# A change to a kernel

A Trainium2 kernel in Tile. Each change is traced through the code before it is run; then its result is given, and at the end why.

## The inputs

From the reference program:

~~~python
D_MODEL = 1024
BATCH = 1
SEQ = 256
DEPTH = 2
N_HEADS = 16
HEAD_DIM = D_MODEL // N_HEADS
ROPE_DIM = HEAD_DIM // 4
ROPE_THETA = 500000.0
ATTN_SCALE = HEAD_DIM ** -0.5
DILATED_PAIRS = ((128, 1), (512, 4), (2048, 16))
N_DIL = len(DILATED_PAIRS)
BAND_BLOCK = 128
MOBA_BLOCK = 256
MOBA_TOPK = 3
MOBA_QCHUNK = 128
D_FF = 2816
CONV_WIDTH = 3
RMS_EPS = 1e-6
N_LAYERS_A = (DEPTH + 1) // 2
N_LAYERS_B = DEPTH // 2
kernel_name = "hybrid_dilated_moba_convffn"
_drawn_inputs = setup_inputs
def setup_inputs(seed: int = 0) -> dict:
    key = jax.random.key(seed)
    ks = jax.random.split(key, 16)
    hd_all = N_HEADS * HEAD_DIM
    def w(k, shape, fan_in):
        return jax.random.normal(k, shape, jnp.float32) * fan_in ** -0.5
    def gain(k, shape):
        return 1.0 + 0.1 * jax.random.normal(k, shape, jnp.float32)
    return {
        'x': jax.random.normal(ks[0], (BATCH, SEQ, D_MODEL), jnp.float32),
        'attn_norm': gain(ks[1], (DEPTH, D_MODEL)),
        'a_w_qkv': w(ks[2], (N_LAYERS_A, D_MODEL, 3 * N_DIL * hd_all), D_MODEL),
        'a_q_norm': gain(ks[3], (N_LAYERS_A, N_DIL, HEAD_DIM)),
        'a_k_norm': gain(ks[4], (N_LAYERS_A, N_DIL, HEAD_DIM)),
        'a_w_o': w(ks[5], (N_LAYERS_A, hd_all, D_MODEL), hd_all),
        'b_w_qkv': w(ks[6], (N_LAYERS_B, D_MODEL, 3 * hd_all), D_MODEL),
        'b_q_norm': gain(ks[7], (N_LAYERS_B, HEAD_DIM)),
        'b_k_norm': gain(ks[8], (N_LAYERS_B, HEAD_DIM)),
        'b_w_o': w(ks[9], (N_LAYERS_B, hd_all, D_MODEL), hd_all),
        'ffn_norm': gain(ks[10], (DEPTH, D_MODEL)),
        'ffn_w_up': w(ks[11], (DEPTH, D_MODEL, 2 * D_FF), D_MODEL),
        'ffn_conv_w': w(ks[12], (DEPTH, CONV_WIDTH, 2 * D_FF), CONV_WIDTH),
        'ffn_conv_b': 0.01 * jax.random.normal(ks[13], (DEPTH, 2 * D_FF), jnp.float32),
        'ffn_w_down': w(ks[14], (DEPTH, D_FF, D_MODEL), D_FF),
    }
def setup_inputs(seed=0):
    import zlib
    import numpy as np
    out = dict(_drawn_inputs(seed))
    spreads = {}
    factors = {'a_q_norm': 2.836,
     'a_k_norm': 2.823,
     'b_q_norm': 3.488,
     'b_k_norm': 3.897,
     'ffn_conv_b': 5.261}
    for name, (base, spread) in spreads.items():
        noise = np.random.default_rng([zlib.crc32(name.encode()), seed]).standard_normal(out[name].shape)
        drawn = base * np.exp(spread * noise) if base else spread * noise
        out[name] = __import__('jax').numpy.asarray(drawn.astype(out[name].dtype))
    for name, factor in factors.items():
        out[name] = (out[name] * factor).astype(out[name].dtype)
    return out
~~~

## The kernel

This version passes the check below.

~~~python
from contextlib import ExitStack
import numpy as np
import concourse.bass as bass
import concourse.tile as tile
from concourse import mybir
from concourse.masks import make_identity
from concourse._compat import with_exitstack
F32 = mybir.dt.float32
F32R = mybir.dt.float32r
I32 = mybir.dt.int32
AF = mybir.ActivationFunctionType
ALU = mybir.AluOpType
AX = mybir.AxisListType
P = 128
D = 1024
S = 256
NH = 16
HD = 64
NG = 3
DFF = 2816
NFB = DFF // P
PK = 8 + 128 + 128 + 2 * 8 * NFB
EPS = 1e-6
HS = 4
SW = HS * HD
NSEC = NH // HS
NEG = -1.0e30
PAIRS = ((128, 1), (512, 4), (2048, 16))
RAW, WB, QB, TB, AHEAD = 6, 8, 5, 6, 5
WARM, GN = 9, 16
LATE = 12
PUMPS = (0, 0, 0, 1, 1, 1, 1, 1, 1, 1, 1)
WIDE = 3
PART_TURNS = 80
PART = {"step_C": 0, "step_A": 1, "step_T": 2, "transpose": 3}
PLANS = (14, 24), (14, 20), (16, 24)
LATER = (0, 1), (2, 3)
C_TURN = (34, 30, 33)
V_TURN = {3: (0, 2), 1: (0, 3)}
OUT_UNITS = ((0, 0), (0, 1), (1, 0), (1, 1), (0, 2), (1, 2), (0, 3), (1, 3))
OUT_ORDER = (((1, (0, 0), (0, 1)), (1, (1, 0), (1, 1), (0, 2)), (2, (0, 3)), (0, (1, 2)), (1, (0, 4)), (0, (0, 5)), (0, (0, 6)),
              (0, (0, 7)), (0, (1, 3)), (1, (1, 4)), (1, (1, 5)), (0, (1, 6)), (0, (1, 7))),
             ((1, (0, 0)), (1, (0, 1)), (1, (0, 2)), (1, (0, 3)), (1, (1, 0)), (1, (0, 4)), (1, (0, 5)), (1, (0, 6)), (1, (0, 7)), (1, (1, 1)),
              (1, (1, 2)), (1, (1, 3)), (1, (1, 4)), (1, (1, 5)), (0, (1, 6)), (0, (1, 7))))
def r32(ap):
    return ap.bitcast(F32)
class Stream:
    def __init__(self, nc, pool, srcs):
        self.nc, self.pool, self.srcs = nc, pool, srcs
        self.raw, self.parts = [], []
        self.taken = self.free = self.done = 0
        self.gone = set()
    def load(self, n=RAW):
        while len(self.raw) < min(len(self.srcs), self.done + n):
            src = self.srcs[len(self.raw)]
            t = self.pool.tile(list(src.shape), F32, name="raw", bufs=RAW)
            if len(src.shape) > 3 and src.shape[2] > 1:
                for i in range(src.shape[1]):
                    self.nc.sync.dma_start(t[:, i], src[:, i])
            else:
                self.nc.sync.dma_start(t, src)
            self.raw.append(t)
    def half(self, k):
        i, h = divmod(k, 2)
        raw = self.raw[i]
        if h == 0:
            self.parts.append([self.pool.tile(list(raw.shape), F32R, name=n, bufs=WB) for n in ("whi", "wlo")])
        hi, lo = self.parts[i]
        self.nc.scalar.activation(hi[:, h], raw[:, h], AF.Copy)
        self.nc.vector.tensor_sub(lo[:, h], raw[:, h], r32(hi[:, h]))
        if h == 1:
            self.done += 1
            self.load()
    def start(self, n=1):
        for _ in range(n):
            if len(self.parts) < min(len(self.srcs), self.free + WB):
                raw = self.raw[len(self.parts)]
                hi = self.pool.tile(list(raw.shape), F32R, name="whi", bufs=WB)
                lo = self.pool.tile(list(raw.shape), F32R, name="wlo", bufs=WB)
                self.nc.scalar.activation(hi, raw, AF.Copy)
                self.parts.append((hi, lo))
    def finish(self, n=WB, end=None):
        while self.done < (len(self.parts) if end is None else end) and n > 0:
            n -= 1
            hi, lo = self.parts[self.done]
            self.nc.vector.tensor_sub(lo, self.raw[self.done], r32(hi))
            self.done += 1
            self.load()
    def pump(self, n=1):
        self.start(n)
        self.finish()
    def take(self, n):
        while len(self.parts) < self.taken + n:
            k = len(self.parts)
            self.pump()
            assert len(self.parts) > k
        self.taken += n
        self.finish(self.taken - self.done)
        return [(i, *self.parts[i]) for i in range(self.taken - n, self.taken)]
    def release(self, *units):
        self.gone.update(u[0] for u in units)
        while self.free in self.gone:
            self.free += 1
@with_exitstack
def trunk_kernel(ctx, tc, x, a_w_qkv, a_w_o, b_w_qkv, b_w_o, ffn_norm, ffn_w_up, ffn_w_down, pack, mask_a, mask_b,
                 x_t, out):
    nc = tc.nc
    cp = ctx.enter_context(tc.tile_pool(name="cp", bufs=1))
    wp = ctx.enter_context(tc.tile_pool(name="wp", bufs=1))
    bp = ctx.enter_context(tc.tile_pool(name="bp", bufs=1))
    sp = ctx.enter_context(tc.tile_pool(name="sp", bufs=1))
    ps = ctx.enter_context(tc.tile_pool(name="ps", bufs=1, space=bass.MemoryType.PSUM))
    ctx.enter_context(tc.manual_schedule())
    def qkv_cols(w, k0, nk, c0, n, stride):
        row = w.shape[1]
        return bass.AP(tensor=w.tensor, offset=w.offset + k0 * P * row + c0,
                       ap=[[row, P], [P * row, nk], [stride, n], [1, SW]])
    def qkv_units(w, ng):
        h3 = ng * NH * HD
        for sec in range(NSEC):
            opening = ng == 3 and sec == 0
            if opening:
                yield from (bass.AP(tensor=w.tensor, offset=w.offset + k * P * w.shape[1],
                                    ap=[[w.shape[1], P], [NH * HD, 2], [h3, 2], [1, SW]]) for k in range(8))
            for g in range(2 if opening else 0, ng):
                c0 = g * NH * HD + sec * SW
                yield from (qkv_cols(w, 2 * u, 2, c0, 2, h3) for u in range(4))
            c0 = 2 * h3 + sec * SW
            if ng == 3:
                yield from (qkv_cols(w, 2 * u, 2, c0, 2, NH * HD) for u in range(4))
                c0 += 2 * NH * HD
            if sec in V_TURN[ng]:
                yield from (qkv_cols(w, 2 * u, 2, 2 * h3 + (2 * NH * HD if ng == 3 else 0) + sec // 2 * 2 * SW, 2, SW)
                            for u in range(4))
    def out_units(w):
        wv = w.rearrange("(k p) n -> p k n", p=P)
        for n, u in OUT_UNITS:
            yield wv[:, 2 * u:2 * u + 2, n * 512:(n + 1) * 512]
    NPAIR = NFB // 2
    NT = 3
    DOWNS = {f: (2 * f - 4, 2 * f - 3) for f in range(2, NPAIR - NT + 2)}
    def ffn_units(l):
        wu = ffn_w_up[l].rearrange("(k p) n -> p k n", p=P)
        wd = ffn_w_down[l].rearrange("(b p) n -> p b n", p=P)
        yield from (qkv_cols(ffn_w_up[l], 2 * u, 2, 0, 2, DFF) for u in range(4))
        for f in range(1, NPAIR):
            for j in range(2):
                c0 = j * DFF + f * 2 * P
                yield from (wu[:, 4 * h:4 * h + 4, c0:c0 + 2 * P] for h in range(2))
            yield from (wd[:, b, :] for b in DOWNS.get(f, ()))
        for b in range(NFB - 2 * NT, NFB):
            yield wd[:, b, :]
    ws = Stream(nc, wp, [u for l, (q, ng, o) in enumerate(((a_w_qkv[0], NG, a_w_o[0]), (b_w_qkv[0], 1, b_w_o[0])))
                         for it in (qkv_units(q, ng), out_units(o), ffn_units(l)) for u in it])
    now = [0]
    first, pre, mid, post = {}, {}, {}, {}
    def at(table, dt, fn, *args):
        table.setdefault(now[0] + dt, []).append((fn, args))
    def turn(fn, pump=2, crowded=False):
        t = now[0]
        end = len(ws.parts) if t >= LATE else None
        n = min(pump, 1 if len(ws.parts) - ws.taken >= AHEAD else 2)
        ws.start(min(n, 1) if crowded else n)
        for f, a in first.pop(t, ()):
            f(*a)
        if crowded:
            ws.start(n - 1)
        ws.finish(1, end)
        for f, a in pre.pop(t, ()):
            f(*a)
        ws.finish(end=end)
        if fn is not None:
            fn()
        late = post.pop(t, [])
        if t < PART_TURNS:
            late.sort(key=lambda fa: PART.get(fa[0].__name__, len(PART)))
        for f, a in late:
            f(*a)
        now[0] += 1
    xg = cp.tile([P, GN + 2 * D], F32, name="xr")
    gn = xg[:, 0:GN].rearrange("p (l k) -> p l k", l=2)
    xr = xg[:, GN:].rearrange("p (c n) -> p c n", c=2)
    x_T = xg[:, GN:].rearrange("p (k t) -> p k t", t=S)
    def warm_table(func):
        nc.scalar.activation(sp.tile([P, 1], F32, name="wt", bufs=1), ones, func)
    def gain_row(l):
        g = cp.tile([P, D], F32, name="gain", bufs=1)
        nc.gpsimd.dma_start(g, ffn_norm[l:l + 1, :].to_broadcast([P, D]))
        return g
    def load_T(k, nk):
        cols = slice(GN + k * S if k else 0, GN + (k + nk) * S)
        nc.sync.dma_start(xg[:, cols], x_t[:, cols])
    load_T(0, 1)
    ident = cp.tile([P, P], F32, name="ident")
    make_identity(nc, ident)
    ones = cp.tile([P, 1], F32, name="ones")
    nc.gpsimd.memset(ones, 1.0)
    mhalf = cp.tile([P, 2 * HS], F32, name="mhalf")
    nc.gpsimd.memset(mhalf, -0.5)
    for k in range(1, RAW + 1):
        ws.load(k)
        load_T(k, 1)
    load_T(RAW + 1, 1)
    pk = cp.tile([P, PK], F32, name="pk")
    nc.sync.dma_start(pk[:, 0:264], pack[:, 0:264])
    mA = cp.tile([P, 768], F32, name="mA")
    mB = cp.tile([P, 384], F32, name="mB")
    gcol = pk[:, 0:8].rearrange("p (j g) -> p j g", j=2)
    tabs = [pk[:, 8 + 64 * l:72 + 64 * l].rearrange("p (c j d) -> p c j d", c=2, j=2) for l in range(2)]
    gbf = pk[:, 136:264].rearrange("p (m d) -> p m d", d=16)
    cwT = [pk[:, 264 + l * 176:440 + l * 176] for l in range(2)]
    CG = cp.tile([P, 2, 4, 2, 16], F32, name="CG")
    SG = cp.tile([P, 2, 4, 2, 16], F32, name="SG")
    gqk = cp.tile([P, 4], F32, name="gqk")
    def gain_tables(l, eng):
        tab, m0, m1 = ((tabs[0], 0, 6), (tabs[1], 6, 8))[l]
        for c in range(2):
            n = m1 - m0
            g = gbf[:, m0:m1]
            o = CG[:, c].rearrange("p g j d -> p (g j) d")[:, m0:m1]
            eng.tensor_mul(o, tab[:, c, 0:1, :].to_broadcast([P, n, 16]), g)
            o = SG[:, c].rearrange("p g j d -> p (g j) d")[:, m0:m1]
            eng.tensor_mul(o[:, :, 0:8], tab[:, c, 1:2, 0:8].to_broadcast([P, n, 8]), g[:, :, 8:16])
            eng.tensor_mul(o[:, :, 8:16], tab[:, c, 1:2, 8:16].to_broadcast([P, n, 8]), g[:, :, 0:8])
    def key_gains():
        nc.gpsimd.tensor_mul(gqk, gcol[:, 0, :], gcol[:, 1, :])
        nc.gpsimd.tensor_scalar(gqk, gqk, HD ** -0.5, None, op0=ALU.mult)
        nc.gpsimd.memset(gqk[0:16, :], HD ** -0.5)
        nc.gpsimd.memset(gqk[64:80, :], HD ** -0.5)
    def rsqrt_pool(ssq, scale, eps, keep=None, eng=nc.gpsimd):
        n = ssq.shape[-1]
        v = sp.tile([P, 2 * HS], F32, name="rs_v", bufs=2)[:, 0:n]
        eng.tensor_scalar(v, ssq, scale, eps, op0=ALU.mult, op1=ALU.add)
        y = sp.tile([P, 2 * HS], F32, name="rs_y", bufs=4)[:, 0:n] if keep is None else keep
        nc.gpsimd.tensor_tensor(y, v, mhalf[:, 0:n], op=ALU.pow)
        return y
    class Norm:
        def __init__(self, dst, c):
            self.dst, self.c = dst, c
            self.acc = sp.tile([P, 2], F32, name="nacc", bufs=2)
        def square(self, h):
            junk = sp.tile([P, 512], F32, name="sq", bufs=2)
            nc.scalar.activation(junk, xr[:, self.c, h * 512:(h + 1) * 512], AF.Square,
                                 accum_out=self.acc[:, h:h + 1])
        def flip(self, src, name="acc", bufs=3):
            t = ps.tile([P, 512], F32, name=name, bufs=bufs)
            for k in range(4):
                nc.tensor.transpose(t[:, k * P:(k + 1) * P], src[:, k * P:(k + 1) * P], ident)
            return t
    class FullNorm(Norm):
        def __init__(self, dst, c, gain):
            super().__init__(dst, c)
            self.gain = gain
        def scale(self):
            ssq = sp.tile([P, 1], F32, name="rn_s", bufs=4)
            nc.gpsimd.tensor_add(ssq, self.acc[:, 0:1], self.acc[:, 1:2])
            r = rsqrt_pool(ssq, 1.0 / D, EPS, sp.tile([P, 1], F32, name="rn_r", bufs=4))
            self.xn = []
            for h in range(2):
                xn = bp.tile([P, 512], F32, name="qk", bufs=5)
                sl = slice(h * 512, (h + 1) * 512)
                nc.vector.scalar_tensor_tensor(xn, xr[:, self.c, sl], r, self.gain[:, sl], op0=ALU.mult, op1=ALU.mult)
                self.xn.append(xn)
        def transpose(self, h):
            split_T(self.dst, h * 4, 4, self.c, self.flip(self.xn[h]))
    class LateNorm(Norm):
        def __init__(self, dst, c, gain):
            super().__init__(dst, c)
            self.gain = gain
        def scale(self):
            self.ssq = sp.tile([P, 1], F32, name="rn_s", bufs=4)
            nc.gpsimd.tensor_add(self.ssq, self.acc[:, 0:1], self.acc[:, 1:2])
            self.offset()
            self.factor()
        def offset(self):
            self.eps = sp.tile([P, 1], F32, name="rn_e", bufs=4)
            nc.gpsimd.tensor_scalar(self.eps, self.ssq, EPS / D, EPS * EPS, op0=ALU.mult, op1=ALU.add)
        def factor(self):
            self.r = rsqrt_pool(self.ssq, 1.0 / D, EPS, sp.tile([P, 1], F32, name="rn_r", bufs=4))
        def transpose(self, h):
            xg = bp.tile([P, 512], F32, name="qk", bufs=5)
            t = self.flip(xr[:, self.c, h * 512:(h + 1) * 512], "S", 4)
            g = self.gain[:, h * 4:h * 4 + 4, None].to_broadcast([P, 4, P])
            nc.vector.tensor_mul(xg.rearrange("p (k t) -> p k t", t=P), t.rearrange("p (k t) -> p k t", t=P), g)
            split_T(self.dst, h * 4, 4, self.c, xg)
    class FirstNorm:
        def __init__(self, dst, gain):
            self.dst, self.gain, self.sq = dst, gain, []
            self.ssq, self.e = (sp.tile([P, 2], F32, name=n, bufs=1) for n in ("rn_s2", "rn_e2"))
        def split(self, k):
            hi, lo, g = self.dst[:, k, 0], self.dst[:, k, 1], self.gain[:, k:k + 1]
            nc.scalar.activation(hi, x_T[:, k], AF.Copy, scale=g)
            nc.vector.scalar_tensor_tensor(lo, x_T[:, k], g, r32(hi), op0=ALU.mult, op1=ALU.subtract)
        def square(self, k):
            sq = bp.tile([P, 2, S], F32, name="qk", bufs=5)
            nc.scalar.activation(sq, x_T[:, k:k + 2], AF.Square)
            self.sq.append(sq)
            if k % 4:
                a, b = self.sq[-2:]
                nc.vector.tensor_add(a, a, b)
                if k == 6:
                    nc.vector.tensor_add(self.sq[0], self.sq[0], a)
        def sums(self):
            acc = ps.tile([P, 512], F32, name="S", bufs=4)
            for c in range(2):
                for i in range(2):
                    nc.tensor.matmul(acc[:, c:c + 1], self.sq[0][:, i, c * P:(c + 1) * P], ones, start=(i == 0), stop=(i == 1))
            nc.scalar.activation(self.ssq, acc[:, 0:2], AF.Copy)
            nc.gpsimd.tensor_scalar(self.e, self.ssq, EPS / D, EPS * EPS, op0=ALU.mult, op1=ALU.add)
        def factors(self):
            self.rt = rsqrt_pool(self.ssq, 1.0 / D, EPS, sp.tile([P, 2], F32, name="rn_r2", bufs=1))
        def of(self, c):
            return FirstChunk(self, c)
    class FirstChunk:
        def __init__(self, both, c):
            self.both, self.c = both, c
            self.eps = both.e[:, c:c + 1]
        @property
        def r(self):
            return self.both.rt[:, self.c:self.c + 1]
    def split_T(dst, k0, nk, c, src_ps, spread=False):
        if spread:
            d = dst[:, k0:k0 + nk].rearrange("p k j (i a c) -> p j c k a i", a=2, c=2)[:, :, c]
            hi, lo = d[:, 0], d[:, 1]
            s = src_ps[:, 0:nk * P].rearrange("p (k a i) -> p k a i", a=2, i=64)
        else:
            cs = slice(c * P, (c + 1) * P)
            hi, lo = dst[:, k0:k0 + nk, 0, cs], dst[:, k0:k0 + nk, 1, cs]
            s = src_ps[:, 0:nk * P].rearrange("p (k t) -> p k t", t=P)
        nc.scalar.activation(hi, s, AF.Copy)
        nc.vector.tensor_sub(lo, s, r32(hi))
    def new_T():
        return cp.tile([P, 8, 2, S], F32R, name="xT", bufs=2)
    def new_acc():
        return ps.tile([P, 512], F32, name="acc", bufs=3)
    def mm3(acc, T, k, c, hi, lo, first, last):
        cs = slice(c * P, (c + 1) * P)
        nc.tensor.matmul(acc, T[:, k, 0, cs], hi, start=first, stop=False)
        nc.tensor.matmul(acc, T[:, k, 1, cs], hi, start=False, stop=False)
        nc.tensor.matmul(acc, T[:, k, 0, cs], lo, start=False, stop=last)
    def attention(xT, norms, ng, g0, mask):
        dil = ng == 3
        moff = 3 * P if dil else P
        aT = new_T()
        def product(done, bank=None):
            box = {}
            def part(c, u):
                def go():
                    if c == 0:
                        box[u] = ws.take(2)
                    if u == 0:
                        box["acc", c] = new_acc() if bank is None or c else ps.tile([P, 512], F32, name=bank, bufs=4)
                    for i, (_, hi, lo) in enumerate(box[u]):
                        if i == 1:
                            for f, a in mid.pop(now[0], ()):
                                f(*a)
                        for kk in range(2):
                            k = (u + i) * 2 + kk
                            mm3(box["acc", c], xT, k, c, hi[:, kk].rearrange("p j n -> p (j n)"),
                                lo[:, kk].rearrange("p j n -> p (j n)"), k == 0, k == 7)
                    if c == 1:
                        ws.release(*box[u])
                    if u == 2:
                        done(c, box["acc", c])
                return go
            for c in range(2):
                for u in (0, 2):
                    yield part(c, u)
        def opening(dones):
            accs = []
            def part(k):
                def go():
                    if k == 0:
                        accs.extend([new_acc(), new_acc()] if g == 0 else
                                    [new_acc(), ps.tile([P, 512], F32, name="O", bufs=1)] for g in range(2))
                    unit, = ws.take(1)
                    for g in range(2):
                        if g == 1:
                            for f, a in mid.pop(now[0], ()):
                                f(*a)
                        hi, lo = (w[:, g].rearrange("p j n -> p (j n)") for w in unit[1:])
                        for i, w in ((0, hi), (1, hi), (0, lo)):
                            for c in range(2):
                                nc.tensor.matmul(accs[g][c], xT[:, k, i, c * P:(c + 1) * P], w,
                                                 start=(k == 0 and i == 0 and w is hi), stop=(k == 7 and w is lo))
                    ws.release(unit)
                    if k == 7:
                        for g in range(2):
                            for c in range(2):
                                dones[g](c, accs[g][c], LATER[g][c])
                return go
            for k in range(8):
                yield part(k)
        def qk_block(sec, g, res, rq):
            res.append(None)
            def done(c, acc, late=None):
                qk = bp.tile([P, 512], F32, name="qk", bufs=5)
                if late is None:
                    squares(acc, c, qk)
                nc.scalar.activation(qk, acc, AF.Copy)
                if late is not None:
                    at(post, late, squares, qk, c, qk)
            def squares(src, c, qk):
                sq = sp.tile([P, 512], F32, name="sq", bufs=2)
                nc.scalar.activation(sq, src, AF.Square)
                at(first, 1, head_sums, c, qk, sq)
            def head_sums(c, qk, sq):
                ssq = sp.tile([P, 8], F32, name="qssq", bufs=2)
                nc.vector.tensor_reduce(ssq, sq.rearrange("p (h d) -> p h d", d=HD), axis=AX.X, op=ALU.add)
                t4 = qk.rearrange("p (j h d) -> p j h d", j=2, d=HD)
                ra = sp.tile([P, 2, HS, 16], F32, name="ra", bufs=1)
                rb = sp.tile([P, 2, HS, 16], F32, name="rb", bufs=1)
                cg = CG[:, c, g0 + g]
                sg = SG[:, c, g0 + g]
                nc.vector.tensor_mul(ra, t4[:, :, :, 0:16], cg[:, :, None, :].to_broadcast([P, 2, HS, 16]))
                rs = rsqrt_pool(ssq, 1.0 / HD, norms[c].eps, eng=nc.vector)
                for lo_, hi_ in ((0, 8), (8, 0)):
                    nc.vector.tensor_mul(rb[:, :, :, lo_:lo_ + 8], t4[:, :, :, hi_:hi_ + 8],
                                         sg[:, :, None, lo_:lo_ + 8].to_broadcast([P, 2, HS, 8]))
                nc.vector.tensor_add(t4[:, :, :, 0:16], ra, rb)
                at(first, 1, factors, c, qk, rs)
            def factors(c, qk, rs):
                h0 = 0 if dil else HS
                if not dil:
                    rq[c] = rs
                t3 = qk.rearrange("p (h d) -> p h d", d=HD)[:, h0:]
                nc.vector.tensor_mul(t3, t3, rs[:, h0:, None].to_broadcast([P, 8 - h0, HD]))
                at(post, 2 if dil and sec == 0 else 1, transpose, c, qk)
            def transpose(c, qk):
                if c == 0:
                    if dil and g > 0:
                        res[g] = [bp.tile([P, 2, 2, P], F32R, name="t0", bufs=TB) for _ in range(2)]
                    elif dil:
                        res[g] = [bp.tile([P, 2, 2, S], F32R, name="kT", bufs=QB) for _ in range(2)]
                    else:
                        res[g] = (bp.tile([P, 2, 2, P], F32R, name="t0", bufs=TB),
                                  bp.tile([P, 2, 2, P], F32R, name="t0", bufs=TB),
                                  bp.tile([P, 2, 2, S], F32R, name="kT", bufs=QB))
                tp = ps.tile([P, 512], F32, name="S", bufs=4) if dil and sec == 0 and g < 2 else new_acc()
                for i in range(4):
                    nc.tensor.transpose(tp[:, i * P:(i + 1) * P], qk[:, i * P:(i + 1) * P], ident)
                q = tp[:, 0:2 * P].rearrange("p (r t) -> p r t", r=2)
                k = tp[:, 2 * P:4 * P].rearrange("p (r t) -> p r t", r=2)
                gk = gqk[:, g0 + g:g0 + g + 1]
                cs = slice(c * P, (c + 1) * P)
                copies, subs = [], []
                def plain(t0):
                    copies.extend(((r32(t0[:, 0]), q, 1.0), (r32(t0[:, 1]), k, gk)))
                def split(hi, lo, src, scale):
                    copies.append((hi, src, 1.0 if scale is None else scale))
                    subs.append((hi, lo, src, scale))
                if dil and g > 0:
                    plain(res[g][c])
                elif dil:
                    qT, kT = res[g]
                    split(kT[:, :, 0, cs], kT[:, :, 1, cs], k, gk)
                    split(qT[:, 0, :, cs], qT[:, 1, :, cs], q, None)
                else:
                    t0, q1, kT = res[g]
                    split(kT[:, :, 0, cs], kT[:, :, 1, cs], k, gk)
                    if c == 0:
                        plain(t0)
                    else:
                        split(q1[:, 0], q1[:, 1], q, None)
                for o, src, scale in copies:
                    nc.scalar.activation(o, src, AF.Copy, scale=scale)
                at(first, 1, second_parts, subs)
            def second_parts(subs):
                for hi, lo, src, scale in subs:
                    if scale is None:
                        nc.vector.tensor_sub(lo, src, r32(hi))
                    else:
                        nc.vector.scalar_tensor_tensor(lo, src, scale, r32(hi), op0=ALU.mult, op1=ALU.subtract)
            return done
        def new_v():
            return bp.tile([P, 2, SW], F32, name="v2", bufs=4)
        def v_first(res):
            def done(c, acc):
                rt = norms[c].r
                t = res[c][1] if res[c] else new_v()
                res[c] = [bp.tile([P, SW], F32, name="v1", bufs=4), t]
                nc.scalar.activation(res[c][0], acc[:, 0:SW], AF.Copy, scale=rt)
                for a in range(2):
                    r = slice(a * 64, (a + 1) * 64)
                    nc.scalar.activation(t[r, a], acc[r, SW:2 * SW], AF.Copy, scale=rt[r])
            yield from product(done)
        def v_last(both):
            def done(c, acc):
                rt = norms[c].r
                if not dil:
                    t = new_v()
                    nc.scalar.activation(t, acc.rearrange("p (s n) -> p s n", s=2), AF.Copy, scale=rt)
                for i, res in enumerate(both):
                    if not dil:
                        res[c] = [t[:, i]]
                        continue
                    if not res[c]:
                        res[c] = [None, new_v()]
                    t = res[c][1]
                    for a in range(2):
                        r = slice(a * 64, (a + 1) * 64)
                        nc.scalar.activation(t[64 - a * 64:128 - a * 64, a], acc[r, i * SW:(i + 1) * SW], AF.Copy,
                                             scale=rt[r])
            yield from product(done)
        O, weights, starts = {}, {}, []
        def step_A(sec, c, heads, qkT, v, rq):
            n = 3 * P if dil else (c + 1) * P
            cs = slice(c * P, (c + 1) * P)
            banks = [ps.tile([P, 512], F32, name="S", bufs=4) for _ in range(len(heads) if dil else 2)]
            place = [(banks[i], 0) if dil else (banks[i % 2], i // 2 * n) for i in range(len(heads))]
            todo = [(s2, o, slice(h % 2 * HD, h % 2 * HD + HD), h // 2) for (s2, o), h in zip(place, heads)]
            pairs = [todo[i:i + 2] for i in range(0, len(heads), 2)]
            for two in pairs:
                if not dil and c == 0:
                    t0 = qkT[0][0]
                    for s2, o, rows, pr in two:
                        nc.tensor.matmul(s2[:, o:o + n], r32(t0[rows, 0, pr]), r32(t0[rows, 1, pr]),
                                         start=True, stop=True)
                    continue
                q, kT = (qkT[0][0][:, :, :, cs], qkT[0][1]) if dil else qkT[0][1:]
                for a, b in ((0, 0), (1, 0), (0, 1)):
                    for s2, o, rows, pr in two:
                        nc.tensor.matmul(s2[:, o:o + S], q[rows, a, pr], kT[rows, pr, b],
                                         start=(a + b == 0), stop=(b == 1))
            for two in pairs if dil else ():
                for a in range(2):
                    r = slice(a * 64, (a + 1) * 64)
                    for j in range(2):
                        t = qkT[1 + (a + j) % 2][c]
                        for s2, o, rows, pr in two:
                            oj = o + S + j * 64
                            nc.tensor.matmul(s2[r, oj:oj + 64], r32(t[rows, 0, pr, r]), r32(t[rows, 1, pr, r]),
                                             start=True, stop=True)
            den, mx, nb_ = (sp.tile([P, 4], F32, name=t, bufs=2) for t in ("den", "mx", "nbias"))
            sm = []
            wide = dil and len(heads) > 2
            for i in (0, 2) if wide else (0,):
                at(pre if i else first, 1, step_E, c, heads, rq, place, n, slice(i, i + 2 if wide else len(heads)), sm, den, mx, nb_)
            at(first, 2, step_R, heads, sm, den, n)
            at(post, 4 if wide else 3 if not dil and sec == NSEC - 1 else 2, step_T, sec, c, heads, v, sm, n)
        def step_E(c, heads, rq, place, n, part, sm, den, mx, nb_):
            t = bp.tile([P, 768], F32, name="sm", bufs=2)
            these = range(len(heads))[part]
            sm.extend(t[:, i * n:(i + 1) * n] for i in range(len(these)))
            for i in these:
                s2, o = place[i]
                nc.vector.tensor_tensor_reduce(
                    out=sm[i], in0=s2[:, o:o + n], in1=mask[:, c * moff:c * moff + n],
                    op0=ALU.add, op1=ALU.max, scale=1.0, scalar=-3.0e38, accum_out=mx[:, i:i + 1])
            if dil:
                nc.vector.tensor_scalar_mul(nb_[:, part], mx[:, part], -1.0)
            else:
                f = rq[c][:, heads[these[0]]:heads[these[-1]] + 1]
                nc.vector.scalar_tensor_tensor(nb_[:, part], mx[:, part], -1.0, f, op0=ALU.mult, op1=ALU.mult)
            for i in these:
                nc.scalar.activation(sm[i], sm[i], AF.Exp, bias=nb_[:, i:i + 1],
                                     scale=1.0 if dil else rq[c][:, heads[i]:heads[i] + 1], accum_out=den[:, i:i + 1])
        def step_R(heads, sm, den, n):
            rd = sp.tile([P, 4], F32, name="rd", bufs=2)
            nc.vector.reciprocal(rd[:, 0:len(heads)], den[:, 0:len(heads)])
            for i in range(len(heads)):
                nc.vector.tensor_scalar(sm[i], sm[i], rd[:, i:i + 1], None, op0=ALU.mult)
        def step_T(sec, c, heads, v, sm, n):
            tot = n * len(heads)
            Tp = [ps.tile([P, 512], F32, name="S", bufs=4) for _ in range((tot + 511) // 512)]
            for b in range(tot // P):
                o = b % 4 * P
                i = b * P % n
                nc.tensor.transpose(Tp[b // 4][:, o:o + P], sm[b * P // n][:, i:i + P], ident)
            at(pre, 1, step_V, sec, c, heads, v, Tp, tot)
        def step_V(sec, c, heads, v, Tp, tot):
            pT = [bp.tile([P, 768], F32, name="pT", bufs=4) for _ in range((tot + 767) // 768)]
            cuts = sorted({*range(0, tot, 512), *range(0, tot, 768)}) + [tot]
            for o, e in zip(cuts, cuts[1:]):
                nc.scalar.activation(pT[o // 768][:, o % 768:o % 768 + e - o], Tp[o // 512][:, o % 512:o % 512 + e - o], AF.Copy)
            whole = sec < NSEC - 1
            key = sec if whole else (sec, c)
            held = weights.pop(key, []) + [(c, heads, pT, v)]
            if heads[-1] < HS - 1 and (whole or not dil) or whole and c == 0:
                weights[key] = held
            else:
                at(post, starts[sec] + C_TURN[sec] - now[0] if whole and dil else 1, step_C, sec, held)
        def step_C(sec, held):
            for c, heads, pT, v in held:
                if heads[0] == 0:
                    both = c and O.get((sec, 0)) is not None and held[0][0] == 0
                    O[sec, c] = O[sec, 0] if both else ps.tile([P, 2, S], F32, name="O", bufs=1)
                nblk = 3 if dil else c + 1
                for i in range(0, len(heads), 2):
                    blocks = [(b, slice(0, P), v[b][0]) for b in range(2 if dil else nblk)]
                    if dil:
                        blocks[1:1] = [(2, slice(a * 64, a * 64 + 64), v[c][1][:, a]) for a in range(2)]
                    for n, (b, q, vb) in enumerate(blocks):
                        for j, h in enumerate(heads[i:i + 2]):
                            o, p = h // 2 * P, ((i + j) * nblk + b) * P % 768
                            t = pT[((i + j) * nblk + b) * P // 768]
                            nc.tensor.matmul(O[sec, c][j * HD:(j + 1) * HD, c, o + q.start:o + q.stop],
                                             vb[:, h * HD:(h + 1) * HD], t[:, p + q.start:p + q.stop],
                                             start=(n == 0), stop=(n == len(blocks) - 1))
                if heads[-1] == HS - 1:
                    at(first, 1, split_T, aT, sec * 2, 2, c, O[sec, c][:, c], dil)
        if dil:
            plan, odd, begin = ([(s, c, (0, 1, 2, 3)) for c, s in enumerate(p)] for p in PLANS)
            last = [(13, 0, (0, 1)), (14, 0, (2, 3)), (15, 1, (0, 1)), (16, 1, (2, 3))]
        else:
            plan, odd, last = ([(s, 0, (0, 1, 2, 3)), (s + 2, 1, (0, 1)), (s + 4, 1, (2, 3))] for s in (6, 5, 7))
        pumps = PUMPS if dil else (2, 0, 0, 2, 1, 2)
        vs = [[None, None] for _ in range(NSEC)]
        for sec in range(NSEC):
            qk, v, rq = [], vs[sec], {}
            starts.append(now[0])
            for s, c, heads in last if sec == NSEC - 1 else begin if dil and sec == 0 else odd if sec % 2 else plan:
                at(post, s, step_A, sec, c, heads, qk, v, rq)
            dones = [qk_block(sec, g, qk, rq) for g in range(ng)]
            if dil and sec == 0:
                gens = [opening(dones), product(dones[2], "S")]
            else:
                gens = [product(d) for d in dones]
            gens += [v_first(v)] if dil else []
            gens += [v_last(vs[sec // 2 * 2:sec // 2 * 2 + 2])] if sec in V_TURN[ng] else []
            fns = [fn for gen in gens for fn in gen]
            if sec == 0:
                fns[0:5] = [fns[i] for i in (range(5) if dil else (0, 1, 4, 2, 3))]
            for i, fn in enumerate(fns):
                turn(fn, pumps[i] if sec == 0 and i < len(pumps) else 2, dil and sec == NSEC - 1 and i > 12)
        return aT
    def out_proj(l, aT, dst):
        gain = gain_row(l)
        acc, units = {}, {}
        norms = [FullNorm(dst, c, gain) for c in range(2)]
        def piece(*idx):
            def go():
                for c, i in idx:
                    n, u = OUT_UNITS[i]
                    if c == 0:
                        units[n, u] = ws.take(1)[0]
                    _, hi, lo = units[n, u]
                    if u == 0:
                        acc[c, n] = ps.tile([P, 512], F32, name="S" if c and n else "acc", bufs=4 if c and n else 3)
                    for kk in range(2):
                        k = 2 * u + kk
                        mm3(acc[c, n], aT, k, c, hi[:, kk], lo[:, kk], k == 0, k == 7)
                    if c == 1:
                        ws.release(units[n, u])
                    if u == 3:
                        sl = xr[:, c, n * 512:(n + 1) * 512]
                        nc.vector.tensor_add(sl, acc[c, n], sl)
                        norms[c].square(n)
                        if n == 1:
                            norms[c].scale()
                            if c == 0:
                                at(post, 3, norms[c].transpose, 0)
                                at(post, 3, norms[c].transpose, 1)
            return go
        for pump, *idx in OUT_ORDER[l]:
            turn(piece(*idx), pump, l == 0)
        at(mid, 1, norms[1].transpose, 0)
        at(post, 1, norms[1].transpose, 1)
    def ffn(xT, l, end):
        cw = cwT[l]
        dacc = []
        acts, dw = {}, {}
        st0 = [{"acc": ps.tile([P, 512], F32, name="S", bufs=4)} for _ in range(2)]
        box = {}
        def first_up(c, i):
            def go():
                if c == 0:
                    box[i] = ws.take(2)
                if i == 0:
                    box["acc"] = new_acc()
                for k in range(4 * i, 4 * i + 4):
                    if k % 4 == 2:
                        for f, a in mid.pop(now[0], ()):
                            f(*a)
                    _, hi, lo = box[i][k // 2 % 2]
                    mm3(box["acc"], xT, k, c, hi[:, k % 2].rearrange("p j n -> p (j n)"),
                        lo[:, k % 2].rearrange("p j n -> p (j n)"), k == 0, k == 7)
                if c == 1:
                    ws.release(*box[i])
                if i == 1:
                    u = bp.tile([P, 512], F32, name="qk", bufs=5)
                    nc.scalar.activation(u, box["acc"], AF.Copy)
                    at(post, 1, flip, c, u)
            return go
        def flip(c, u):
            for j in range(2):
                for e in range(2):
                    o = e * S + c * P
                    nc.tensor.transpose(st0[j]["acc"][:, o:o + P], u[:, j * S + e * P:j * S + e * P + P], ident)
            if c == 1:
                for j in range(2):
                    st0[j]["t"] = bp.tile([P, 512], F32, name="qk", bufs=5)
                    at(pre, 1 + 2 * j, conv, 0, j, st0[j])
        banks = [0]
        def up_wide(f, j, e, st):
            def go():
                if e == 0:
                    st["u"] = ws.take(2)
                    st["t"] = bp.tile([P, 512], F32, name="qk", bufs=5)
                    st["acc"] = bp.tile([P, 768], F32, name="sm", bufs=2)[:, 0:512]
                banks[0] += 1
                acc = ps.tile([P, 512], F32, name="O", bufs=1) if banks[0] % 4 == 2 else new_acc()
                es = slice(e * P, (e + 1) * P)
                for k in range(8):
                    _, hi, lo = st["u"][k // 4]
                    nc.tensor.matmul(acc, hi[:, k % 4, es], xT[:, k].rearrange("p j t -> p (j t)"),
                                     start=(k == 0), stop=False)
                    nc.tensor.matmul(acc[:, S:2 * S], lo[:, k % 4, es], xT[:, k, 0], start=False, stop=(k == 7))
                at(first, 1, join, e, acc, st)
                if e == 1:
                    ws.release(*st["u"])
                    at(first if f == NPAIR - 1 and j else pre, 1, conv, f, j, st)
            return go
        def join(e, acc, st):
            small = bp.tile([P, 768], F32, name="pT", bufs=4)[:, 0:S]
            nc.scalar.activation(small, acc[:, S:2 * S], AF.Copy)
            nc.vector.tensor_add(st["acc"][:, e * S:(e + 1) * S], acc[:, 0:S], small)
        def up(f, j, e, st):
            def go():
                if e == 0:
                    st["u"], st["acc"] = ws.take(2), new_acc()
                    st["t"] = bp.tile([P, 512], F32, name="qk", bufs=5)
                o = st["acc"][:, e * S:(e + 1) * S]
                for k in range(8):
                    _, hi, lo = st["u"][k // 4]
                    es = slice(e * P, (e + 1) * P)
                    nc.tensor.matmul(o, hi[:, k % 4, es], xT[:, k, 0], start=(k == 0), stop=False)
                    nc.tensor.matmul(o, hi[:, k % 4, es], xT[:, k, 1], start=False, stop=False)
                    nc.tensor.matmul(o, lo[:, k % 4, es], xT[:, k, 0], start=False, stop=(k == 7))
                if e == 1:
                    ws.release(*st["u"])
                    at(first if f == NPAIR - 1 and j else pre, 1, conv, f, j, st)
            return go
        def conv(f, j, st):
            t = st["t"]
            us = [st["acc"][:, e * S:(e + 1) * S] for e in range(2)]
            ts = [t[:, e * S:(e + 1) * S] for e in range(2)]
            bs = [j * NFB + 2 * f + e for e in range(2)]
            for u, o, b in zip(us, ts, bs):
                nc.scalar.activation(o, u, AF.Identity, bias=cw[:, 132 + b:133 + b], scale=cw[:, 88 + b:89 + b])
            for d, first_tap in ((1, 44), (2, 0)):
                for u, o, b in zip(us, ts, bs):
                    nc.vector.scalar_tensor_tensor(o[:, d:S], u[:, 0:S - d], cw[:, first_tap + b:first_tap + b + 1],
                                                   o[:, d:S], op0=ALU.mult, op1=ALU.add)
            if j == 0:
                nc.scalar.activation(st["t"], st["t"], AF.Silu)
                acts[f] = st["t"]
            else:
                g = acts[f]
                nc.vector.tensor_mul(g, g, st["t"])
                ah = bp.tile([P, 2, 512], F32R, name="kT", bufs=QB)
                nc.scalar.activation(ah[:, 0], g, AF.Copy)
                at(first, 1, nc.vector.tensor_sub, ah[:, 1], g, r32(ah[:, 0]))
                acts[f] = ah
        PAUSE = (1, 1, 1, NFB - 3)
        def down(b, c, ns=(0, 1), piece=None):
            f, e = divmod(b, 2)
            cs = slice(e * S + c * P, e * S + (c + 1) * P)
            if not dacc:
                dacc.extend([ps.tile([P, 512], F32, name="S", bufs=4) for _ in range(2)] for _ in range(2))
            if b not in dw:
                dw[b] = ws.take(1)[0]
            _, hi, lo = dw[b]
            pieces = [(dacc[c][n], slice(n * 512, (n + 1) * 512), b == 0, b == NFB - 1 or (l, c, n, b) == PAUSE) for n in ns]
            for o, sl, start, stop in [piece] if piece else pieces:
                nc.tensor.matmul(o, acts[f][:, 0, cs], hi[:, sl], start=start, stop=False)
                nc.tensor.matmul(o, acts[f][:, 1, cs], hi[:, sl], start=False, stop=False)
                nc.tensor.matmul(o, acts[f][:, 0, cs], lo[:, sl], start=False, stop=stop)
            if c == 1 and ns and ns[-1] == 1:
                ws.release(dw[b])
        def downs(b):
            def go():
                for c in range(2):
                    down(b, c)
            return go
        for c in range(2):
            for j in range(2):
                turn(first_up(c, j), c + j)
        for f in range(1, NPAIR):
            for j in range(2):
                st = {}
                for e in range(2):
                    turn((up_wide if f >= WIDE else up)(f, j, e, st), 2)
                    if j == 1 and f in DOWNS:
                        turn(downs(DOWNS[f][e]))
        rest = list(range(NFB - 2 * NT, NFB))
        def tail(c, bs, ns):
            def go():
                for b in bs:
                    down(b, c, ns)
                if bs[-1] == NFB - 1:
                    for n in ns:
                        end(c, n, dacc[c][n])
            return go
        def rest_of(n):
            sl = slice(n * 512, (n + 1) * 512)
            nc.vector.tensor_add(xr[:, 1, sl], dacc[1][n], xr[:, 1, sl])
        def last(bs, n):
            def go():
                for c0, o in ((n * 512, ps.tile([P, 512], F32, name="O", bufs=1)), (n * 512 + S, new_acc())):
                    for b in bs:
                        down(b, 1, (), (o[:, 0:S], slice(c0, c0 + S), b == bs[0], b == bs[-1]))
                    end(1, n, o[:, 0:S], c0)
                ws.release(*(dw[b] for b in bs))
            return go
        for pump, c, b, *ns in ((1, 0, 0, 0, 1), (1, 0, 2, 0, 1), (0, 1, 0, 0, 1), (2, 0, 4, 0), (1, 0, 4, 1),
                                (0, 1, 2, 0, 1), (0, 1, 4, 0), (0, 1, 4, 1)):
            if l == 1 and c == 1 and ns == [1]:
                turn(last(rest[b:b + 2], 1))
            else:
                turn(tail(c, rest[b:b + 2], ns), pump)
            if l == 1 and c == 1 and b == 2:
                rest_of(1)
    xT = new_T()
    norm = FirstNorm(xT, gn[:, 0])
    norms = [norm.of(c) for c in range(2)]
    def ready(n):
        for h in range(2):
            n.transpose(h)
    warm = ps.tile([P, 512], F32, name="S", bufs=4)
    nc.scalar.activation(sp.tile([P, 512], F32, name="sq", bufs=2)[:, 0:P], ident, AF.Copy)
    for i in range(WARM):
        nc.tensor.matmul(warm[:, 0:P], ident, ident, start=True, stop=True)
    for k in range(8):
        norm.split(k)
        ws.half(2 * k)
        ws.half(2 * k + 1)
        if k > 2 and k % 2:
            norm.square(k - 3)
    norm.square(6)
    at(post, 4, gain_tables, 0, nc.vector)
    at(post, 5, key_gains)
    at(post, 6, norm.sums)
    at(post, 40, gain_tables, 1, nc.gpsimd)
    at(post, 7, norm.factors)
    at(post, 8, nc.sync.dma_start, mA, mask_a)
    at(post, 12, nc.sync.dma_start, pk[:, 264:PK], pack[:, 264:PK])
    at(post, 20, nc.sync.dma_start, mB, mask_b)
    aT = attention(xT, norms, NG, 0, mA)
    for c in range(2):
        nc.gpsimd.dma_start(xr[:, c, :], x[0, c * P:(c + 1) * P, :])
    xT = new_T()
    out_proj(0, aT, xT)
    xT2 = new_T()
    norms2 = [LateNorm(xT2, c, gn[:, 1]) for c in range(2)]
    def end0(c, n, acc):
        sl = xr[:, c, n * 512:(n + 1) * 512]
        nc.vector.tensor_add(sl, acc, sl)
        norms2[c].square(n)
        if n == 1:
            norms2[c].scale()
            if c == 0:
                at(post, 1, ready, norms2[0])
    ffn(xT, 0, end0)
    at(first, 2, ready, norms2[1])
    at(post, 2, warm_table, AF.Exp)
    aT = attention(xT2, norms2, 1, 3, mB)
    xT = new_T()
    out_proj(1, aT, xT)
    def end1(c, n, acc, c0=None):
        c0 = n * 512 if c0 is None else c0
        sl = slice(c0, c0 + acc.shape[-1])
        nc.vector.tensor_add(xr[:, c, sl], acc, xr[:, c, sl])
        nc.sync.dma_start(out[0, c * P:(c + 1) * P, sl], xr[:, c, sl])
    ffn(xT, 1, end1)
_INS = ["x", "a_w_qkv", "a_w_o", "b_w_qkv", "b_w_o", "ffn_norm", "ffn_w_up", "ffn_w_down"]
def _transposed(x, norm):
    return np.concatenate([_gains(norm), x[0][_classes()].reshape(S, 8, P).transpose(2, 1, 0).reshape(P, 8 * S)], 1)
def _gains(norm):
    return norm.reshape(-1, P).T
def _rope():
    f = np.float32
    inv = f(500000.0) ** (-np.arange(0, 16, 2, dtype=f) / f(16))
    ang = np.arange(S, dtype=f)[:, None] * inv.astype(f)[None, :]
    cos, sin = np.cos(ang).astype(f), np.sin(ang).astype(f)
    return np.stack([np.concatenate([cos, cos], 1), np.concatenate([-sin, sin], 1)], 1)
def _pack(a_q_norm, a_k_norm, b_q_norm, b_k_norm, ffn_conv_w, ffn_conv_b):
    g = np.stack([np.concatenate([a_q_norm[0], b_q_norm]), np.concatenate([a_k_norm[0], b_k_norm])])
    col = np.tile(g.transpose(2, 0, 1).reshape(HD, 8), (2, 1))
    rope = _rope().reshape(S, 32)
    tab = [r.reshape(2, P, 32).transpose(1, 0, 2).reshape(P, 64) for r in (rope[_classes()], rope)]
    rows = np.broadcast_to(g[:, :, 0:16].transpose(1, 0, 2).reshape(1, 128), (P, 128))
    taps = np.concatenate([ffn_conv_w, ffn_conv_b[:, None]], 1).reshape(2, 4 * 2 * NFB, P)
    return np.concatenate([col, *tab, rows, taps[0].T, taps[1].T], 1)
def _classes():
    return np.concatenate([np.arange(r, S, 4) for r in (0, 2, 1, 3)])
def _constants():
    f = np.float32
    t = np.arange(S)[:, None]
    s = np.arange(S)[None, :]
    d = t - s
    ms = [np.where((d >= 0) & (d % dil == 0) & (d <= w), f(0), f(NEG)).astype(f) for w, dil in PAIRS]
    o = _classes()
    mask_a = []
    for c in range(2):
        q = o[c * P:(c + 1) * P]
        mask_a.append(ms[0][q][:, o])
        A, B = q[:64], q[64:]
        mask_a.append(np.block([[ms[1][A][:, A], ms[2][A][:, A]], [ms[2][B][:, B], ms[1][B][:, B]]]))
    mask_a = np.concatenate(mask_a, 1)
    caus = np.where(d >= 0, f(0), f(NEG)).astype(f)
    mask_b = np.concatenate([caus[:P, :P], caus[P:, :]], 1)
    return {"mask_a": mask_a, "mask_b": mask_b}
def kernel(**inputs):
    import concourse.bacc as _bacc
    from concourse.bass_utils import run_bass_kernel_spmd as _run
    nc = _bacc.Bacc("TRN2", target_bir_lowering=False, num_devices=1, dynamic_dma_scratch_size=4096)
    arrays, args = {}, []
    inputs = {k: np.asarray(v) for k, v in inputs.items()}
    small = ("a_q_norm", "a_k_norm", "b_q_norm", "b_k_norm", "ffn_conv_w", "ffn_conv_b")
    more = {"pack": _pack(*(inputs[k] for k in small)), **_constants(), "x_t": _transposed(inputs["x"], inputs["attn_norm"])}
    for name in _INS + list(more):
        a = np.ascontiguousarray(more[name] if name in more else inputs[name])
        arrays[f"in_{name}_dram"] = a
        args.append(nc.dram_tensor(f"in_{name}_dram", a.shape, mybir.dt.from_np(a.dtype), kind="ExternalInput").ap())
    args.append(nc.dram_tensor("out_0_dram", (1, S, D), F32, kind="ExternalOutput").ap())
    with tile.TileContext(nc) as tc:
        trunk_kernel(tc, *args)
    r = _run(nc, [arrays], core_ids=[0])
    return r.results[0]["out_0_dram"]
~~~

## The check

Each version is built for the chip and then run in the instruction-level simulator with its race detector on. The run must end, and the outputs must be finite and agree with the reference within bounds. A version can fail by a data race, a semaphore race, a deadlock, NaN or inf, wrong values, a read of memory that it has not written, or a refusal by the build. The simulator fills memory that was never written with NaN and refuses most reads of bytes that still belong to an earlier tile. Tile gives a tile its slot at its first write; tiles of one tag take their slots in the order in which the code first writes them, while other ready work may be reordered; a deadlock over slots is found when the kernel is built.

## Change 1, to the kernel above

~~~diff
--- before.py
+++ after.py
@@ -537,7 +537,7 @@
             for i in (0, 2) if wide else (0,):
                 at(pre if i else first, 1, step_E, c, heads, rq, place, n, slice(i, i + 2 if wide else len(heads)), sm, den, mx, nb_)
             at(first, 2, step_R, heads, sm, den, n)
-            at(post, 4 if wide else 3 if not dil and sec == NSEC - 1 else 2, step_T, sec, c, heads, v, sm, n)
+            at(post, (3 if sec == NSEC - 1 and c == 0 else 4) if wide else 3 if not dil and sec == NSEC - 1 else 2, step_T, sec, c, heads, v, sm, n)
         def step_E(c, heads, rq, place, n, part, sm, den, mx, nb_):
             t = bp.tile([P, 768], F32, name="sm", bufs=2)
             these = range(len(heads))[part]
@@ -601,7 +601,7 @@
                     at(first, 1, split_T, aT, sec * 2, 2, c, O[sec, c][:, c], dil)
         if dil:
             plan, odd, begin = ([(s, c, (0, 1, 2, 3)) for c, s in enumerate(p)] for p in PLANS)
-            last = [(13, 0, (0, 1)), (14, 0, (2, 3)), (15, 1, (0, 1)), (16, 1, (2, 3))]
+            last = [(13, 0, (0, 1, 2, 3)), (17, 1, (0, 1, 2, 3))]
         else:
             plan, odd, last = ([(s, 0, (0, 1, 2, 3)), (s + 2, 1, (0, 1)), (s + 4, 1, (2, 3))] for s in (6, 5, 7))
         pumps = PUMPS if dil else (2, 0, 0, 2, 1, 2)
@@ -702,10 +702,11 @@
                 acc = ps.tile([P, 512], F32, name="O", bufs=1) if banks[0] % 4 == 2 else new_acc()
                 es = slice(e * P, (e + 1) * P)
                 for k in range(8):
-                    _, hi, lo = st["u"][k // 4]
-                    nc.tensor.matmul(acc, hi[:, k % 4, es], xT[:, k].rearrange("p j t -> p (j t)"),
+                    nc.tensor.matmul(acc, st["u"][k // 4][1][:, k % 4, es], xT[:, k].rearrange("p j t -> p (j t)"),
                                      start=(k == 0), stop=False)
-                    nc.tensor.matmul(acc[:, S:2 * S], lo[:, k % 4, es], xT[:, k, 0], start=False, stop=(k == 7))
+                for k in range(8):
+                    nc.tensor.matmul(acc[:, S:2 * S], st["u"][k // 4][2][:, k % 4, es], xT[:, k, 0],
+                                     start=False, stop=(k == 7))
                 at(first, 1, join, e, acc, st)
                 if e == 1:
                     ws.release(*st["u"])
~~~

### Trace

1. Hunks.
 - step_A: the delay before `step_T` becomes 3 when `wide`, `sec == NSEC - 1` and `c == 0`. It touches tags `S`, `sm`, `pT`.
 - `last` for `dil`: four two-head entries at 13 to 16 become two four-head entries at 13 and 17.
 - `up_wide`: the hi and lo matmuls move into two loops over `k` on one `acc` bank.

2. Turn numbers for layer A. Section 0 has 8+4+4+4 = 20 turns, section 1 has 16, section 2 has 20 (`V_TURN[3]` is (0, 2)), section 3 has 16. Starts are 0, 20, 36, 56, and `out_proj` runs turns 72 to 84.
 New chain for c=0: step_A post 69, step_E first and pre 70, step_R first 71, step_T post 72, step_V pre 73, step_C post 74, split_T first 75.
 For c=1: step_A post 73, step_E 74, step_R 75, step_T post 77, step_V pre 78, step_C post 79, split_T first 80. All these turns exist.

3. Are the operands of step_A ready at 69? It reads `qkT[0]` and `qkT[1 + (a + j) % 2][c]`. For g=2, c=0, `done` runs at turn 65, head_sums 66, factors 67, transpose post 68: before 69. For c=1, `done` is at 67, head_sums 68, factors 69, transpose post 70, and step_A comes at 73. Group 0 finished long before. The list `qk` is read when step_A runs, so the entries exist.

4. `S` has four banks. Section 2's last use is step_T at 64, read by step_V at 65; section 3's q/k transposes take `new_acc()`, since `S` needs `sec == 0`.
 step_A c=0 takes 4 at 69, all read by step_E at 70. step_T c=0 has tot = 4*384 = 1536, so 3 banks at 72, read at pre 73. step_A c=1 takes 4 at post 73, after those reads, and step_E frees them at 74.
 `out_proj` then takes one for `acc[1, 1]`: item (1, 2) is unit (1, 0) at turn 75, held until (1, 7) at 84. step_T c=1 at 77 needs 3: 1+3 = 4, an exact fit. step_V frees them at 78, and the next `S` writes come in the feed-forward part after 84. No allocation waits on a reader emitted later.

5. `sm` has two slots, and a wide step takes both, one per step_E part. Section 2's c=1 pair was last read by step_T at 64. The c=0 pair is written at 70 and last read by step_T at 72; the c=1 pair is written at 74. With the old delay of 4, step_T c=0 would have fallen on 73; 72 is still after step_R at 71.
 The part in `first` appends sm[0], sm[1] before the part in `pre` appends sm[2], sm[3], so head order holds. `den`, `mx`, `nbias` have two slots and four columns, matching four heads.

6. `pT` has four slots. Section 2 holds four until its step_C at 36+33 = 69. Section 3 writes two at 73, consumed at 74, and two at 78, consumed at 79. Indices: head 2 gives 2*3*128 = 768, hence `pT[1]`, column 0; head 3 block 2 gives column 640. That matches the cuts in step_V.

7. step_C for section 3 keys on `(sec, c)`. `heads[-1]` is 3, so the first condition is false, and `whole and c == 0` is false: the else branch schedules it one turn later. For c=1, `held[0][0] == 0` is false, so a new `O` tile is taken at 79; the c=0 tile was read at first 75, and section 2's at first 70. The single `O` slot is free each time. Its `v` is written by turn 71, before 74.

8. Does `out_proj` read aT before its write? Unit u reads section u. u=3 for c=0 runs at 78 and 79, after split_T at 75. For c=1 it runs at 83 and 84, after 80. u=2 starts at 76, after 70. The data is written before each read in program order, so Tile orders them.

9. `up_wide`: units are `(i, hi, lo)`, so index 1 is hi and index 2 is lo. k=0 hi has `start=True` over all 512 columns; k=1..7 hi accumulate; then k=0..7 lo add into columns 256 to 511, with bits already set. The Trainium skill's PSUM page says a matmul without first_mm adds where the bit is set, and a stop flag has no hardware effect. No second start hits the bank. The left half also lacked a stop before. Only the fp32 summation order differs. `join` and `ws.release` follow both loops, and operand dtypes and shapes are unchanged.

10. Layer B: `wide` is false there, its `last` is untouched, and the delay expression gives the same 3 or 2.

11. The riskiest access is step_T c=1 taking three `S` banks beside the held `acc[1, 1]`. It is closed by step_E reading all four score banks at turn 74 and by `(tot + 511) // 512` = 3. No fault was found; a pass is forecast.

Verdict before the run: it passes the check (chance of passing: 93 in 100).

### Result

The version read memory that it had not written, or went out of bounds.

~~~text
RuntimeError: Attempt to read data for sbuf tensor xT_229 (id: 54) accessed memory that's partially uninitialized
~~~

## Trying a fix

The message reports a read of a tensor named `xT`, number 229, only partly written. The name fits any `new_T()` tile; the one that matches is likely `aT`. With `dil` true, `split_T` takes its `spread` branch: `(i a c)` makes column 4i + 2a + c, so chunk 0 fills only even columns and chunk 1 the odd ones. `mm3` reads contiguous halves, so each `out_proj` chunk needs both writes. The new entry `(17, 1, (0, 1, 2, 3))` gives `step_A` at 73, `step_T` 77, `step_C` 79 and `split_T` in first 80. Pieces (0, 6) and (0, 7) read section 3 at 78 and 79. Before the change, the last write was at 77. Step 8 missed the interleaving. Section 3's readers must follow turn 80. Reordering `OUT_ORDER[0]` supplies that, keeping both four-head steps and their four `S` banks. Sections 0 to 2 are whole by 70; layer B writes contiguous halves.

~~~diff
--- before.py
+++ after.py
@@ -39,6 +39,6 @@
 V_TURN = {3: (0, 2), 1: (0, 3)}
 OUT_UNITS = ((0, 0), (0, 1), (1, 0), (1, 1), (0, 2), (1, 2), (0, 3), (1, 3))
-OUT_ORDER = (((1, (0, 0), (0, 1)), (1, (1, 0), (1, 1), (0, 2)), (2, (0, 3)), (0, (1, 2)), (1, (0, 4)), (0, (0, 5)), (0, (0, 6)),
-              (0, (0, 7)), (0, (1, 3)), (1, (1, 4)), (1, (1, 5)), (0, (1, 6)), (0, (1, 7))),
+OUT_ORDER = (((1, (0, 0), (0, 1)), (1, (1, 0), (1, 1), (0, 2)), (2, (0, 3)), (0, (1, 2)), (1, (0, 4)), (0, (0, 5)), (0, (1, 3)),
+              (0, (1, 4)), (0, (0, 6)), (1, (0, 7)), (1, (1, 5)), (0, (1, 6)), (0, (1, 7))),
              ((1, (0, 0)), (1, (0, 1)), (1, (0, 2)), (1, (0, 3)), (1, (1, 0)), (1, (0, 4)), (1, (0, 5)), (1, (0, 6)), (1, (0, 7)), (1, (1, 1)),
               (1, (1, 2)), (1, (1, 3)), (1, (1, 4)), (1, (1, 5)), (0, (1, 6)), (0, (1, 7))))
~~~

Pieces (1, 3) and (1, 4) fill turns 78 and 79 from units already taken; section 3 is read from 80, after `split_T`. Units are still taken in order 0 to 7. The first norm's transposes move to post 84, before turn 85 reads them, and `acc` has been read by then. At 84 both norms hold four of five `qk` slots. `acc[1, 1]` plus three `step_T` banks still fit `S`. The remaining risk is a stream or slot slip. Chance of passing: 91 in 100.

The patched version passed the check.

The run confirms that the kernel passes once section 3 is read from turn 80; the patch only moves pieces of `out_proj`, whose matmuls read `aT`, so the pass bears out that the named tile was `aT`. The patched version was not run on a chip. The patch cures the fault and keeps every hunk of the change, giving up the early (0, 6) and (0, 7). "Section 3's readers must follow turn 80" is too strict: (0, 6) runs in turn 80, after `first`. A shorter delay before the second `step_T` is another place to look.

## Why change 1 failed

The rule comes from the code: a contiguous half of a tile whose chunks are interleaved is whole only after both chunks' writes. The old entry `(16, 1, (2, 3))` with delay 2 kept the last write one turn ahead of the first read.

A chip would be harmed (not run): the read is emitted before the write, so no dependency makes it wait, and stale bytes enter the projection.

The trace in hindsight. Step 8 went wrong. It asked the right question but answered "u=3 for c=0 runs at 78 and 79, after split_T at 75", taking chunk c's `split_T` to fill exactly the columns `cs` that chunk c's projection reads. That holds only in the `else` branch of `split_T`, and layer A takes the other one. Step 8's own figures, c=1 written at 80 and c=0 read at 78, then show the fault.

Step 11 inherits the error in naming the `S` banks as the riskiest access. The patched version leaves that access as it was and passes. The turn numbers of step 2 recount correctly. The trace named no fault at all.

To carry over. When a change delays a producer or brings a reader forward in a hand-placed schedule, compare the column pattern of each write with that of each read. If the chunks' writes are interleaved across the tile, a read of a contiguous range must follow every chunk's write that lands in that range.
